# A change to a kernel

A Trainium2 kernel in raw Bass. Each change is traced through the code before it is run; then its result is given, and at the end why.

## The inputs

From the reference program:

~~~python
D_MODEL = 1024
BATCH = 1
SEQ = 512
DEPTH = 1
DEC_BATCH = 8
DEC_SEQ = 4
PAST_LEN = 4096
PAGE_SIZE = 128
GLA_HEADS = 4
GLA_DV = D_MODEL // (2 * GLA_HEADS)
GLA_DK = GLA_DV // 2
GLA_RANK = 16
GLA_TAU = 16.0
GLA_CHUNK = 64
GLA_WIDTH = GLA_HEADS * GLA_DV
NSA_HEADS = 8
NSA_KV_HEADS = 2
NSA_GROUP = NSA_HEADS // NSA_KV_HEADS
NSA_HEAD_DIM = D_MODEL // (2 * NSA_HEADS)
NSA_WIDTH = NSA_HEADS * NSA_HEAD_DIM
CMP_BLK = 32
CMP_STRIDE = 16
CMP_HIDDEN = 2 * NSA_HEAD_DIM
SLC_BLK = 64
SLC_TOP_N = 16
WINDOW = 512
NSA_QBLK = 64
FORCE_BONUS = 1e4
NEG = -1e30
MIX_WIDTH = GLA_WIDTH + NSA_WIDTH
D_FF = -(-8 * D_MODEL // (3 * 256)) * 256
ALPHA = (2 * DEPTH) ** 0.25
BETA = (8 * DEPTH) ** -0.25
KV_W = 2 * NSA_KV_HEADS * NSA_HEAD_DIM
IN_SIZES = (GLA_HEADS * GLA_DK, GLA_HEADS * GLA_DK, GLA_WIDTH, GLA_RANK, GLA_WIDTH,
            NSA_WIDTH, KV_W, KV_W, KV_W, 3 * NSA_HEADS)
IN_WIDTH = sum(IN_SIZES)
IN_SPLITS = tuple(int(v) for v in np.cumsum(IN_SIZES)[:-1])
~~~

The reference program's inputs, by name, type and shape:

~~~text
x_prompt: float32 [1, 512, 1024]
x_sample: float32 [8, 4, 1024]
state_gla: float32 [1, 8, 4, 64, 128]
cache_cmp_kv: float32 [1, 320, 128, 2, 2, 64]
cache_slc_kv: float32 [1, 320, 128, 2, 2, 64]
cache_win_kv: float32 [1, 8, 512, 2, 2, 64]
page_table: int32 [8, 32]
c_prompt: float32 [1, 1024]
c_sample: float32 [8, 1024]
ln_in_g: float32 [1024]
ln_in_b: float32 [1024]
w_ada: float32 [1, 1024, 6144]
b_ada: float32 [1, 6144]
w_in: float32 [1, 1024, 2856]
gla_w_a2: float32 [1, 16, 256]
gla_b_a: float32 [1, 256]
gla_norm_g: float32 [1, 128]
cmp_pe: float32 [1, 32, 2, 64]
cmp_w1: float32 [1, 2, 2048, 128]
cmp_b1: float32 [1, 2, 128]
cmp_w2: float32 [1, 2, 128, 64]
w_o: float32 [1, 1024, 1024]
ln1_g: float32 [1, 1024]
ln1_b: float32 [1, 1024]
w_ffn_in: float32 [1, 1024, 5632]
w_ffn_out: float32 [1, 2816, 1024]
ln2_g: float32 [1, 1024]
ln2_b: float32 [1, 1024]
~~~

## The kernel

This version passes the check below. Parts that the changes do not touch are left out, as marked.

~~~python
from contextlib import ExitStack
import concourse.bass as bass
from concourse import mybir
ALU = mybir.AluOpType
ACT = mybir.ActivationFunctionType
F32 = mybir.dt.float32
I32 = mybir.dt.int32
U32 = mybir.dt.uint32
AX = mybir.AxisListType
P = 128
D = 1024
KD = D // P
LP = 512
TT = LP // P
DB, DS = 8, 4
LS = DB * DS
NT = LP + LS
NC = 1 + DB
# ... lines 19 to 21 left out
GH, DK, DV = 4, 64, 128
RANK, TAU = 16, 16.0
CH = 32
NCH = LP // CH
NH, G, R, HD = 8, 2, 4, 64
ROWS = G * R * DS
KVW = 2 * G * HD
PAGES, PSZ = 32, 128
PAST = PAGES * PSZ
WIN = 512
SPAN = PAST // P
SEG = 16
# ... lines 34 to 36 left out
NCP = NSEGP - 1
HID = 128
JP = SEG // 2
# ... lines 40 to 42 left out
ZQG, ZKG, ZVG, ZRG, ZQN, ZKV = 0, 2, 4, 8, 12, 16
ZT = 22
MISC = RANK + 3 * NH
C_WIN, C_XW, C_XS, C_SLC, C_CMP = 0, WIN, WIN + DS, WIN + 2 * DS, WIN + 2 * DS + PAST
C_ALL = C_CMP + NCS + 1
# ... lines 48 to 58 stand in the diff
    (y_t, gla_p, gla_s, cmp_p, cmp_s, slc_p, slc_s, win_p, win_s) = out
    gate_scr = nc.dram_tensor("gate_scr", (LS, R, G, 3), F32, kind="Internal").ap()
    with ExitStack() as ctx:
        def sb(name, shape, dt=F32):
            return ctx.enter_context(nc.sbuf_tensor(name, shape, dt))
        sems = {}
        def sem(name):
            if name not in sems:
                sems[name] = ctx.enter_context(nc.semaphore(name))
            return sems[name]
        RX = sb("trunk", [P, KD * NT])
        RM = sb("mixreg", [P, KD * NT])
        RZ = sb("zreg", [P, ZT * NT])
        W1 = sb("w1", [P, 2, 2, JP, HID])
        RR = sb("ringreg", [P, RING * SLOT])
        RC = sb("creg", [P, SPAN * KVW])
        RS = sb("sreg", [P, SPAN * KVW + 4 * KVW])
        X = RX[:, :].rearrange("p (k t) -> p k t", k=KD)
        XC = RM[:, :].rearrange("p (k t) -> p k t", k=KD)
        MIXT = XC
        U = RC[:, 0:KD * NT].rearrange("p (k t) -> p k t", k=KD)
        SQ = RS[:, 0:KD * NT].rearrange("p (k t) -> p k t", k=KD)
        Z = RZ[:, :].rearrange("p (k t) -> p k t", k=ZT)
        HT = Z
        ring = [RR[:, s * SLOT:(s + 1) * SLOT] for s in range(RING)]
        wslot = [r.rearrange("p (k c) -> p k c", k=KD) for r in ring]
        wslot1 = [r.rearrange("p (k h c) -> p k h c", k=KD, h=2) for r in ring]
        wslot2 = [r[:, 0:KF // 2 * P].rearrange("p (k c) -> p k c", c=P) for r in ring]
        ident = sb("ident", [P, P])
        ones = sb("ones", [P, P])
        pen = sb("pen", [P, LP])
        mod = sb("mod", [P, 6, KD, NC])
        cs = sb("cs", [P, KD, NC])
        cth = sb("cth", [P, KD, NC])
        bada = sb("bada", [P, 6, KD])
        lnv = sb("lnv", [P, 6, KD])
        rstd = sb("rstd", [P, NT])
        w2 = sb("w2", [P, 2, HD])
        pe_t = sb("pe_t", [P, 2, 2, JP])
        cb1 = sb("cb1", [P, 2])
        cbias = sb("cbias", [P, 2])
        wa2 = sb("wa2", [RANK, GH * DK])
        ba = sb("ba", [P, 2])
        gng = sb("gng", [P, 1])
        zM = sb("zM", [MISC, NT])
        GT = sb("GT", [P, TT + 1, MISC])
        zS = sb("zS", [P, 8, LS])
        grow = sb("grow", [ROWS, DB, 3])
        ptab = sb("ptab", [P, DB], I32)
# ... lines 108 to 123 left out
        gdec = sb("gdec", [P, 2, NCH + DB])
        gares = sb("gares", [P, 2, NC])
        wpen = sb("wpen", [ROWS, WIN + 2 * DS])
        PS = ctx.enter_context(nc.psum_tensor("PS", [P, 8, 512], F32))
# ... lines 128 to 134 stand in the diff
        GW = 2 * NT
        LA, BC, DM, DL = (RR[:, i * GW:(i + 1) * GW].rearrange("p (h t) -> p h t", h=2) for i in range(4))
        ATT = RR[:, 2 * GW:2 * GW + 16 * P].rearrange("p (h t i) -> p h t i", h=GH, t=TT)
        SQG = RR[:, 0:GH * NT].rearrange("p (h t) -> p h t", h=GH)
# ... lines 139 to 142 left out
        TH = RC[:, 0:GH * NT].rearrange("p (h t) -> p h t", h=GH)
# ... lines 144 to 146 left out
        rmask = RC[:, 7552:7552 + NT]
# ... lines 148 to 169 left out
        SBV = SBF.rearrange("p (t c x) -> p t c x", t=SPAN, c=2)
        WBF = RS[:, SPAN * KVW:SPAN * KVW + 4 * KVW]
        WBV = WBF.rearrange("p (t c x) -> p t c x", t=4, c=2)
        XTS = RR[:, :].rearrange("p (u g n) -> p u g n", u=16, g=G)
        KT = RZ[:, 0:SPAN * P]
        KTW = RZ[:, 4096:4096 + WIN]
# ... lines 176 to 188 left out
        def matmul(o, lhsT, rhs, start, stop, **kw):
            return nc.tensor.matmul(o, lhsT, rhs, start=start, stop=stop, **kw)
        block = ctx.enter_context(nc.Block())
        @block.sync
        def _(sp):
            sp.dma_start(X, a["x_t"]).then_inc(sem("x_in"), 16)
            def stretch(src, base, count, views):
                full = count // RING
                with sp.Fori(0, full) as i:
                    for k in range(RING):
                        sp.wait_ge(sem("weights_used"), i * (2 * RING) + 2 * (base + k - RING + 1))
                        s = (base + k) % RING
                        sp.dma_start(views[s], src[bass.ds(i * RING + k, 1)].rearrange("o p x -> p (o x)")
                                     ).then_inc(sem(f"ring_full{s}"), 16)
                for n in range(base + full * RING, base + count):
                    sp.wait_ge(sem("weights_used"), 2 * (n - RING + 1))
                    sp.dma_start(views[n % RING], src[n - base]).then_inc(sem(f"ring_full{n % RING}"), 16)
            for n in range(RING):
                sp.dma_start(ring[n], a["w_ada"][n]).then_inc(sem(f"ring_full{n}"), 16)
# ... lines 208 to 218 stand in the diff
            for o, c in ((cmp_p, 512), (slc_p, 768), (win_p, 1024)):
                sp.dma_start(o.rearrange("(t p) c -> p t c", p=P), VT[:, 0:TT, c:c + KVW]).then_inc(sem("kv_out"), 16)
            for o, c in ((cmp_s, 512), (slc_s, 768)):
                sp.dma_start(o, VT[0:LS, TT, c:c + KVW]).then_inc(sem("kv_out"), 16)
# ... lines 223 to 227 left out
            sp.dma_start(gate_scr.rearrange("t r g j -> t (r g j)"), GT[0:LS, TT, RANK:MISC]).then_inc(sem("gate_out"), 16)
# ... lines 229 to 249 left out
            def batch(b, waited):
# ... lines 251 to 254 left out
                sp.dma_start(WBF, a["win"][bass.ds(b, 1)].rearrange("o (p t) c -> p (o t c)", p=P)).then_inc(sem("win_in"), 16)
                sp.dma_start(VX[:, 0, :], win_s[bass.ds(b, 1), WIN - DS:WIN, P:KVW].rearrange("o q c -> (o q) c")).then_inc(sem("win_in"), 16)
                sp.dma_start(VX[:, 1, :], slc_s.rearrange("(b q) c -> b q c", q=DS)[bass.ds(b, 1), :, P:KVW].rearrange("o q c -> (o q) c")).then_inc(sem("win_in"), 16)
            batch(0, False)
            with sp.Fori(1, DB) as b:
# ... lines 260 to 265 stand in the diff
            sp.dma_start(y_t, X).then_inc(sem("y_out"), 16)
            sp.wait_ge(sem("y_out"), 16)
# ... lines 268 to 285 stand in the diff
            fill(bmask[:, :], 1.0)
            fill(rsum[:, :], 0.0)
            fill(wpen[:, :], 0.0)
            fill(bpen[:, :], 0.0)
            fill(impA[:, :], 0.0)
            fill(qbd[:, :, :, :], 0.0)
            nsel = [0]
            def sel(t, op, base, pattern, cm, fillv):
                nsel[0] += 1
# ... lines 295 to 301 stand in the diff
            sel(smask[:, :], ALU.is_ge, 0, [[1, LS]], -1, 0.0)
            sel(bmask[:, :], ALU.is_ge, 0, [[-DS, DB]], 1, 0.0)
            for d in range(-(R - 1), R):
                sel(rsum[:, :], ALU.not_equal, DS * d, [[-1, ROWS]], 1, 1.0)
                sel(bmask[:, :], ALU.is_ge, DS - 1, [[DS, DB]], -1, 0.0)
            sel(bpen[:, :], ALU.not_equal, 0, [[1, NB]], 0, 1e4)
            sel(bpen[:, :], ALU.not_equal, -(NB - 1), [[1, NB]], 0, 1e4)
            sel(bpen[:, :], ALU.not_equal, -(NB - 2), [[1, NB]], 0, 1e4)
            nc.gpsimd.iota(pidx[:, :], pattern=[[0, 1]], base=0, channel_multiplier=1).then_inc(sem("pidx"), 1)
            pool.wait_ge(sem("pidx"), 1)
            sel(rsum[0:ROWS, 0:ROWS // 2], ALU.is_ge, ROWS // 2 - 1, [[0, ROWS // 2]], -1, 0.0)
            sel(rsum[0:ROWS, ROWS // 2:ROWS], ALU.is_ge, -(ROWS // 2), [[0, ROWS // 2]], 1, 0.0)
            pool.wait_ge(sem("pool_sel"), nsel[0])
            nc.gpsimd.memset(top8[:, :, :], 0.0).then_inc(sem("pool_consts"), 1)
            pool.wait_ge(sem("pool_consts"), 1)
            nc.gpsimd.memset(rmask, 1.0).then_inc(sem("rmask0"), 1)
            pool.wait_ge(sem("rmask0"), 1)
# ... lines 319 to 324 stand in the diff
            pool.wait_ge(sem("pcp0"), 1)
            nc.gpsimd.affine_select(out=pcp, in_=pcp, compare_op=ALU.is_ge, fill=NEG, base=-(2 * SEG - 1),
                                    pattern=[[P, TT], [-SEG, NCP]], channel_multiplier=1).then_inc(sem("pcp"), 1)
            pool.wait_ge(sem("pcp"), 1)
            pool.wait_ge(sem("segp_t"), 16)
            pool.wait_ge(sem("idx"), 1)
            for b in range(DB):
# ... lines 332 to 334 left out
                nc.gpsimd.indirect_dma_start(out=RC[:, :], out_offset=None, in_=a["cmp"],
                                             in_offset=bass.IndirectOffsetOnAxis(ap=idx[:, b:b + 1], axis=0)
# ... lines 337 to 342 left out
                nc.gpsimd.indirect_dma_start(out=SBF, out_offset=None, in_=a["slc"],
                                             in_offset=bass.IndirectOffsetOnAxis(ap=idx[:, b:b + 1], axis=0)
                                             ).then_inc(sem("slc_in"), 16)
        @block.tensor
        def _(pe):
            def ln_mean(base):
                for k in range(KD):
                    matmul(stat[0][:, 0:LP], ones[:, :], X[:, k, 0:LP], k == 0, k == KD - 1)
                    last = matmul(stat[0][:, LP:NT], ones[:, :], X[:, k, LP:NT], k == 0, k == KD - 1)
                last.then_inc(sem("ln_mean"), 1)
            def ln_var(nth):
                for k in range(KD):
                    pe.wait_ge(sem("ln_sq"), nth * KD + k + 1)
                    matmul(stat[1][:, 0:LP], ones[:, :], SQ[:, k, 0:LP], k == 0, k == KD - 1)
                    last = matmul(stat[1][:, LP:NT], ones[:, :], SQ[:, k, LP:NT], k == 0, k == KD - 1)
# ... lines 358 to 405 stand in the diff
                cols = slice(t * P, t * P + n)
                if t >= 2:
                    pe.wait_ge(sem("rows_ready"), 3 * (t - 1))
                bank = 4 * (t % 2)
                for q, z in enumerate(src):
                    last = nc.tensor.transpose(PS[0:n, bank + q // 4, (q % 4) * P:(q % 4 + 1) * P], Z[:, z, cols], ident[:, :])
                    if q == 3 or q == 7:
# ... lines 413 to 418 stand in the diff
                                  n == 0, n == 2 * JP - 1)
            last.then_inc(sem("pe_bias"), 1)
            for h in range(2):
                matmul(stat[h][:, 0:LP], wa2[:, h * P:(h + 1) * P], zM[0:RANK, 0:LP], True, True)
                matmul(stat[h][:, LP:NT], wa2[:, h * P:(h + 1) * P], zM[0:RANK, LP:NT], True, True).then_inc(sem("decay_x"), 1)
            pe.wait_ge(sem("gla_q"), 4)
            for h in range(GH):
# ... lines 426 to 431 left out
                last = matmul(PS[0:LS, h % 2, 256 + hp * LS:256 + (hp + 1) * LS],
                              E[1][lo:lo + DK, hp, LP:NT], E[0][lo:lo + DK, hp, LP:NT], True, True)
            last.then_inc(sem("gla_att"), 1)
            for h in range(2):
                for t in range(TT + 1):
                    n = P if t < TT else LS
                    last = nc.tensor.transpose(PS[0:n, 4 + t // 2, ((t % 2) * 2 + h) * P:((t % 2) * 2 + h + 1) * P],
                                               E[3][:, h, t * P:t * P + n], ident[:, :])
# ... lines 440 to 478 left out
            for h in range(GH):
# ... lines 480 to 485 left out
                matmul(dense[h % 2][:, LP:NT], ones[:, :], SQG[:, h, LP:NT], True, True).then_inc(sem("gla_ms"), 1)
# ... lines 487 to 610 left out
            def turn(b):
                nc.tensor.transpose(PS[:, 7, 3 * P:3 * P + ROWS], osb, ident[0:ROWS, 0:ROWS]).then_inc(sem("o_t"), 1)
            def batch(b, waited):
# ... lines 614 to 643 left out
                for n in range(9):
# ... lines 645 to 649 left out
                    for t in range(4):
                        src = SBV[:, 4 * n - 4 + t, 0, :] if n else WBV[:, t, 0, :]
# ... lines 652 to 669 left out
                for g in range(G):
                    for s in range(2):
                        n = P if s == 0 else NCS - P
                        last = matmul(PS[0:n, 4, s * P + g * HD:s * P + (g + 1) * HD],
                                      hgx[:, g * NCS + s * P:g * NCS + s * P + n], w2[:, 1, :], True, True)
                last.then_inc(sem("cmp_v"), 1)
            batch(0, False)
            with pe.Fori(1, DB) as b:
# ... lines 678 to 683 left out
            for k in range(N_O):
                slot_ready(S_O, 0, k)
                for f in range(2):
                    pe.wait_ge(sem("res_free"), 2 * k + f + 1)
# ... lines 688 to 694 stand in the diff
                    slot_ready(S_F1, i, k)
                    for f in range(2):
                        pe.wait_ge(sem("h_ready" if f else "gate_free"), i * RING + k + (2 if f else 1))
                        project(lambda c: wslot1[(S_F1 + k) % RING][:, c, f, :], f, U).then_inc(sem("weights_used"), 1)
            full = N_F1 // RING
            with pe.Fori(0, full) as i:
                ffn_in(i, range(RING))
            ffn_in(full, range(N_F1 - full * RING))
            pe.wait_ge(sem("h_ready"), N_F1 + 2)
            with pe.Fori(0, N_F2 // RING) as i:
                for k in range(RING):
                    f = k // 2
                    slot_ready(S_F2, i, k)
# ... lines 708 to 710 left out
                    for c in range(KF // 2):
                        h = (k % 2) * (KF // 2) + c
                        matmul(dense[f][:, 0:LP], w[:, c, :], HT[:, h, 0:LP], h == 0, h == KF - 1)
                        last = matmul(dense[f][:, LP:NT], w[:, c, :], HT[:, h, LP:NT], h == 0, h == KF - 1)
                    last.then_inc(sem("weights_used"), 2)
            pe.wait_ge(sem("x_res"), 2 * KD)
            ln_mean(2)
            ln_var(2)
        @block.scalar
        def _(act):
            step = [0]
            def link(ins):
                step[0] += 1
                ins.then_inc(sem("act_step"), 1)
                act.wait_ge(sem("act_step"), step[0])
            def ln_act(nth, g, last=False):
                for k in range(KD):
                    act.wait_ge(sem("ln_cent"), nth * KD + k + 1)
                    nc.scalar.activation(SQ[:, k, :], XC[:, k, :], ACT.Square).then_inc(sem("ln_sq"), 1)
                act.wait_ge(sem("ln_rec"), nth + 1)
                nc.scalar.activation(rstd[:, :], rstd[:, :], ACT.Sqrt).then_inc(sem("ln_rstd"), 1)
                for k in range(KD):
# ... lines 733 to 750 stand in the diff
                bank = 4 * (t % 2)
                for q, w in ((0, 512), (1, 512), (2, 256)):
                    act.wait_ge(sem("rows_t"), 3 * t + q + 1)
                    if q == 2:
                        nc.scalar.activation(GT[0:n, t, :], PS[0:n, bank + 2, 256:256 + MISC], ACT.Copy).then_inc(sem("gt"), 1)
                    nc.scalar.activation(VT[0:n, t, q * 512:q * 512 + w], PS[0:n, bank + q, 0:w], ACT.Copy).then_inc(sem("rows_ready"), 1)
            act.wait_ge(sem("gt"), TT + 1)
            nc.scalar.activation(GT[:, 0:TT, RANK:MISC], GT[:, 0:TT, RANK:MISC], ACT.Tanh, scale=0.5).then_inc(sem("gates_tanh"), 1)
            nc.scalar.activation(GT[0:LS, TT, RANK:MISC], GT[0:LS, TT, RANK:MISC], ACT.Tanh, scale=0.5).then_inc(sem("gates_tanh"), 1)
            for h in range(2):
                act.wait_ge(sem("decay_x"), h + 1)
                link(nc.scalar.activation(DM[:, h, :], stat[h], ACT.Abs, bias=ba[:, h:h + 1]))
            link(nc.scalar.activation(DL[:, :, :], DM[:, :, :], ACT.Exp, scale=-1.0))
            nc.scalar.activation(DM[:, :, :], DL[:, :, :], ACT.Ln, bias=1.0).then_inc(sem("decay_ln"), 1)
            act.wait_ge(sem("gla_sums"), 5)
            for n, (src, s) in enumerate(((DM, 1.0), (DM, -1.0), (BC, 1.0), (DL, 1.0))):
                nc.scalar.activation(E[n][:, :, :], src[:, :, :], ACT.Exp, scale=s / TAU).then_inc(sem("gla_exp"), 1)
# ... lines 768 to 772 left out
            for h in range(GH):
                nc.scalar.activation(MIXT[:, h, LP:NT], PS[:, 4 + h % 2, h * LS:(h + 1) * LS], ACT.Copy).then_inc(sem("gla_cp"), 1)
# ... lines 775 to 838 left out
            def batch(b, waited):
# ... lines 840 to 845 left out
                nc.scalar.activation(knew[:, :, :], zS[:, 4:6, bass.ds(b * DS, DS)], ACT.Copy).then_inc(sem("batch_q"), 1)
# ... lines 847 to 870 left out
                for n in range(9):
                    act.wait_ge(sem("kt_t"), b * 9 + n + 1)
                    dst = KT[:, (n - 1) * 512:n * 512] if n else KTW
                    nc.scalar.activation(dst, PS[:, n % 2, :], ACT.Copy).then_inc(sem("kt_ev"), 1)
# ... lines 875 to 881 left out
            with act.Fori(1, DB) as b:
# ... lines 883 to 885 left out
            for k in range(KD):
                nc.scalar.activation(X[:, k, :], X[:, k, :], ACT.Copy, scale=ALPHA).then_inc(sem("x_alpha"), 1)
            ln_act(1, 2)
            act.wait_ge(sem("ln_u"), 2 * (KD + 1))
            for k in range(KD):
                nc.scalar.activation(X[:, k, :], X[:, k, :], ACT.Copy, scale=ALPHA).then_inc(sem("x_alpha"), 1)
            def gate(i, n):
                for k in range(n):
                    act.wait_ge(sem("weights_used"), i * 8 + 2 * S_F1 + 2 * k + 1)
                    act.wait_ge(sem("h_ready"), i * RING + k + 1)
                    nc.scalar.activation(SQ[:, k % 2, :], dense[0], ACT.Tanh, scale=0.5).then_inc(sem("gate_th"), 1)
            full = N_F1 // RING
            with act.Fori(0, full) as i:
                gate(i, RING)
            gate(full, N_F1 - full * RING)
            ln_act(2, 4)
        @block.vector
        def _(dve):
            step = [0]
            def link(ins):
# ... lines 906 to 921 stand in the diff
                    dve.wait_ge(sem("ln_x"), nth * KD + k + 1)
                    nc.vector.tensor_scalar(U[:, k, 0:LP], X[:, k, 0:LP], mod[:, chunk + 1, k, 0:1], mod[:, chunk, k, 0:1],
                                            ALU.mult, ALU.add).then_inc(sem("ln_u"), 1)
                us = U[:, :, LP:NT].rearrange("p k (b q) -> p k b q", q=DS)
                xs = X[:, :, LP:NT].rearrange("p k (b q) -> p k b q", q=DS)
# ... lines 927 to 935 stand in the diff
            dve.sem_inc(sem("dense_free"), 2)
# ... lines 937 to 942 stand in the diff
            link(nc.vector.tensor_copy(pmodf[:, :], pmod[:, :]))
            nc.vector.tensor_scalar(idx[:, :], ptab[:, :], 4.0, None, ALU.mult).then_inc(sem("idx4"), 1)
            dve.wait_ge(sem("idx4"), 1)
            nc.vector.tensor_scalar(idx[:, :], idx[:, :], pmodf[:, 0:1], None, ALU.add).then_inc(sem("idx"), 1)
            dve.wait_ge(sem("pool_consts"), 1)
            for q in range(DS):
                link(nc.vector.tensor_scalar(smx[:, 0, 0:1], pmodf[0:ROWS, 0:1], float(q), NEG, ALU.is_ge, ALU.mult))
                link(nc.vector.tensor_copy(wpen[:, q * P:q * P + 1], smx[:, 0, 0:1]))
                link(nc.vector.tensor_scalar(smx[:, 0, 1:2], pmodf[0:ROWS, 0:1], float(q), NEG, ALU.is_lt, ALU.mult))
                link(nc.vector.tensor_copy(wpen[:, WIN + q:WIN + q + 1], smx[:, 0, 1:2]))
                link(nc.vector.tensor_copy(wpen[:, WIN + DS + q:WIN + DS + q + 1], smx[:, 0, 1:2]))
# ... lines 954 to 984 stand in the diff
            nc.vector.tensor_scalar(GT[0:LS, TT, RANK:MISC], GT[0:LS, TT, RANK:MISC], 0.5, 0.5, ALU.mult, ALU.add).then_inc(sem("gates_ready"), 1)
            dve.wait_ge(sem("pe_bias"), 1)
            nc.vector.tensor_tensor(cbias[:, :], PS[:, 6, 0:2], cb1[:, :], ALU.add).then_inc(sem("cbias"), 1)
            dve.wait_ge(sem("decay_ln"), 1)
            for h in range(2):
                link(nc.vector.tensor_scalar(LA[:, h, :], stat[h], ba[:, h:h + 1], 0.0, ALU.add, ALU.min))
            link(nc.vector.tensor_tensor(LA[:, :, :], LA[:, :, :], DM[:, :, :], ALU.subtract))
            dve.wait_ge(sem("rmask"), 2)
            for h in range(2):
                link(nc.vector.tensor_tensor_scan(BC[:, h, :], rmask, LA[:, h, :], 0.0, ALU.mult, ALU.add))
            nc.vector.memset(S0P[:, 0, :], 0.0).then_inc(sem("gla_sums"), 1)
            nc.vector.memset(S1[:, 0, :], 0.0)
            for lo, hi, n, w in ((0, LP, NCH, CH), (LP, NT, DB, DS)):
                b4 = BC[:, :, lo:hi].rearrange("p h (c i) -> p h c i", i=w)
                shp4 = [P, 2, n, w]
                nc.vector.tensor_tensor(DM[:, :, lo:hi].rearrange("p h (c i) -> p h c i", i=w), b4,
                                        b4[:, :, :, w // 2 - 1:w // 2].to_broadcast(shp4), ALU.subtract).then_inc(sem("gla_sums"), 1)
                nc.vector.tensor_tensor(DL[:, :, lo:hi].rearrange("p h (c i) -> p h c i", i=w),
                                        b4[:, :, :, w - 1:w].to_broadcast(shp4), b4, ALU.subtract).then_inc(sem("gla_sums"), 1)
# ... lines 1004 to 1007 left out
            nc.vector.tensor_copy(decs, E[2][:, :, LP + DS - 1:NT:DS]).then_inc(sem("gla_dec"), 1)
# ... lines 1009 to 1015 left out
            for h2 in range(2):
                for c in range(4):
                    rows = slice(c * CH, (c + 1) * CH)
                    nc.vector.tensor_tensor(
                        RR[rows, 2 * GW:2 * GW + 16 * P].rearrange("p (a b t i) -> p a b t i", a=2, b=2, t=TT)[:, :, h2, :, rows],
                        PS[rows, h2, 0:256].rearrange("p (a t i) -> p a t i", a=2, t=TT),
                        gmask[rows, :].unsqueeze(1).unsqueeze(1).to_broadcast([CH, 2, TT, CH]), ALU.mult).then_inc(sem("gla_attm"), 1)
                nc.vector.tensor_tensor(ATTS.rearrange("p (a b) i -> p a b i", b=2)[:, :, h2, :],
                                        PS[0:LS, h2, 256:256 + 2 * LS].rearrange("p (a i) -> p a i", a=2),
                                        smask[:, :].unsqueeze(1).to_broadcast([LS, 2, LS]), ALU.mult).then_inc(sem("gla_attm"), 1)
# ... lines 1026 to 1032 left out
            for h in range(GH):
                if h >= 1:
                    dve.wait_ge(sem("gla_us"), h)
                nc.vector.tensor_tensor(VMB, VT[0:LS, TT, h * DV:(h + 1) * DV].unsqueeze(1).to_broadcast([LS, DB, DV]),
                                        bmask[:, :].unsqueeze(2).to_broadcast([LS, DB, DV]), ALU.mult).then_inc(sem("gla_vm"), 1)
# ... lines 1038 to 1047 left out
            for h in range(GH):
# ... lines 1049 to 1051 left out
                nc.vector.reciprocal(SQG[:, h, :], SQG[:, h, :]).then_inc(sem("gla_rec"), 1)
# ... lines 1053 to 1077 left out
            nc.vector.tensor_tensor(by_tile, by_tile, pcst[:, 0, :].unsqueeze(2).to_broadcast(tiles_), ALU.subtract).then_inc(sem("nsa_cx"), 1)
# ... lines 1079 to 1087 left out
            nc.vector.tensor_tensor(by_tile, by_tile, pcst[:, 2, :].unsqueeze(2).to_broadcast(tiles_), ALU.mult).then_inc(sem("nsa_cp"), 1)
# ... lines 1089 to 1093 left out
            base = step[0]
            PER = 2 + 16 * 5
            with dve.Fori(0, R // 2) as i:
                count = [0]
                def lk(ins):
                    count[0] += 1
                    ins.then_inc(sem("dve_step"), 1)
                    dve.wait_ge(sem("dve_step"), i * PER + base + count[0])
# ... lines 1102 to 1140 left out
            for r in range(R):
                nc.vector.tensor_scalar(zS[:, r, :], Z[:, ZQN + r, LP:NT], HD ** -0.5, None, ALU.mult).then_inc(sem("zs"), 1)
            nc.vector.tensor_copy(zS[:, 4, :], Z[:, ZKV + 4, LP:NT]).then_inc(sem("zs"), 1)
            nc.vector.tensor_copy(zS[:, 5, :], Z[:, ZKV + 2, LP:NT]).then_inc(sem("zs"), 1)
# ... lines 1145 to 1270 left out
            with dve.Fori(1, DB) as b:
# ... lines 1272 to 1279 left out
            for f in range(KD):
                dve.wait_ge(sem("weights_used"), 2 * S_O + f + 1)
                if f:
                    dve.wait_ge(sem("x_res"), f)
                ga = mod[:, 2, f, :]
                x = X[:, f, :]
                nc.vector.scalar_tensor_tensor(out=x[:, 0:LP], in0=dense[f % 2][:, 0:LP], scalar=ga[:, 0:1], in1=x[:, 0:LP],
                                               op0=ALU.mult, op1=ALU.add)
                t = rstd[:, 0:LS].rearrange("p (b q) -> p b q", q=DS)
                nc.vector.tensor_tensor(t, dense[f % 2][:, LP:NT].rearrange("p (b q) -> p b q", q=DS),
                                        ga[:, 1:NC].unsqueeze(2).to_broadcast([P, DB, DS]), ALU.mult).then_inc(sem("res_free"), 1)
# ... lines 1291 to 1297 stand in the diff
                for k in range(n):
                    dve.wait_ge(sem("gate_th"), i * RING + k + 1)
                    th = SQ[:, k % 2, :]
                    nc.vector.scalar_tensor_tensor(out=th, in0=th, scalar=1.0, in1=dense[0], op0=ALU.add, op1=ALU.mult).then_inc(sem("gate_free"), 1)
                    dve.wait_ge(sem("gate_free"), i * RING + k + 2)
                    dve.wait_ge(sem("weights_used"), i * 8 + 2 * S_F1 + 2 * k + 2)
                    nc.vector.scalar_tensor_tensor(out=HT[:, bass.ds(i * RING + k, 1), :].rearrange("p o t -> p (o t)"), in0=dense[1],
                                                   scalar=0.5, in1=th, op0=ALU.mult, op1=ALU.mult).then_inc(sem("h_ready"), 1)
            full = N_F1 // RING
            with dve.Fori(0, full) as i:
                hidden(i, RING)
            hidden(full, N_F1 - full * RING)
            dve.wait_ge(sem("x_alpha"), 2 * KD)
            with dve.Fori(0, KD // 2) as i:
                for f in range(2):
                    nc.vector.tensor_copy(gares[:, f, :], mod[:, 5, bass.ds(i * 2 + f, 1), :].rearrange("p o c -> p (o c)")).then_inc(sem("gares"), 1)
                    dve.wait_ge(sem("gares"), i * 2 + f + 1)
                    ga = gares[:, f, :]
                    dve.wait_ge(sem("weights_used"), i * 8 + 2 * S_F2 + 4 * (f + 1))
                    dve.wait_ge(sem("x_res"), i * 2 + KD + f)
                    x = X[:, bass.ds(i * 2 + f, 1), :].rearrange("p o t -> p (o t)")
                    nc.vector.scalar_tensor_tensor(out=x[:, 0:LP], in0=dense[f][:, 0:LP], scalar=ga[:, 0:1], in1=x[:, 0:LP],
                                                   op0=ALU.mult, op1=ALU.add)
                    t = rstd[:, 0:LS].rearrange("p (b q) -> p b q", q=DS)
                    nc.vector.tensor_tensor(t, dense[f][:, LP:NT].rearrange("p (b q) -> p b q", q=DS),
                                            ga[:, 1:NC].unsqueeze(2).to_broadcast([P, DB, DS]), ALU.mult).then_inc(sem("res_free"), 1)
                    dve.wait_ge(sem("res_free"), i * 2 + KD + f + 3)
                    nc.vector.tensor_tensor(x[:, LP:NT], x[:, LP:NT], rstd[:, 0:LS], ALU.add).then_inc(sem("x_res"), 1)
# ... lines 1326 to 1328 left out
def kernel(**inputs):
# ... lines 1330 to 1341 left out
    w_in = v["w_in"][0]
# ... lines 1343 to 1355 left out
        "w_ada": tiles(v["w_ada"][0], 2), "b_ada": vec(v["b_ada"][0]).reshape(P, 6, KD),
        "lnv": np.stack([vec(v[n].reshape(-1)) for n in ("ln_in_g", "ln_in_b", "ln1_g", "ln1_b", "ln2_g", "ln2_b")], 1),
        "w_in": tiles(w_main, 2), "w_misc": w_misc.reshape(KD, P, MISC).transpose(1, 0, 2).reshape(P, -1),
# ... lines 1359 to 1383 left out
~~~

## The check

Each version is built for the chip and then run in the instruction-level simulator with its race detector on. The run must end, and the outputs must be finite and agree with the reference within bounds. A version can fail by a data race, a semaphore race, a deadlock, NaN or inf, wrong values, a read of memory that it has not written, or a refusal by the build. The simulator fills memory that was never written with NaN and refuses most reads of bytes that still belong to an earlier tile.

## Change 1, to the kernel above

~~~diff
--- before.py
+++ after.py
@@ -48,11 +48,12 @@
 NPT = 4 + SPAN + 2 + 2
 PART = (DS + PAST) // 4
 RING, SLOT = 4, 2 * P * KD
-N_ADA1, N_IN, N_ADA2, N_O, N_F1, N_F2 = 8, 12, 16, 4, 22, 16
+N_ADA1, N_IN, N_ADA3, N_O, N_F1, N_F2 = 8, 12, 4, 4, 22, 16
 S_IN = N_ADA1
-S_ADA2 = S_IN + N_IN
-S_O = S_ADA2 + N_ADA2
-S_F1 = S_O + N_O
+TURNS = N_IN // RING
+S_O = S_IN + 2 * N_IN
+S_ADA3 = S_O + N_O
+S_F1 = S_ADA3 + N_ADA3
 S_F2 = S_F1 + N_F1
 S_END = S_F2 + N_F2
 def build(nc, a, out):
@@ -128,7 +129,9 @@
         PF = PS[:, :, :].rearrange("p b c -> p (b c)")
         dense = [PF[:, (4 + 2 * b) * 512:(4 + 2 * b) * 512 + NT] for b in range(2)]
         stat = [PF[:, 2 * b * 512:2 * b * 512 + NT] for b in range(2)]
-        pmods = PS[:, 4, 0:KD * NC].rearrange("p (k c) -> p k c", k=KD)
+        def pmods(bank):
+            return PS[:, bank, 0:KD * NC].rearrange("p (k c) -> p k c", k=KD)
+        ada_rows = [RS[0:NC, 4352 + b * 2 * P:4352 + (b + 1) * 2 * P] for b in range(2)]
         VW = DV * GH + 3 * KVW
         VT = RS[:, 0:(TT + 1) * VW].rearrange("p (t c) -> p t c", t=TT + 1)
         S1 = RS[:, (TT + 1) * VW:(TT + 1) * VW + (NCH + 1) * P].rearrange("p (c v) -> p c v", c=NCH + 1)
@@ -208,11 +211,20 @@
             for n in range(RING, N_ADA1):
                 sp.wait_ge(sem("weights_used"), 2 * (n - RING + 1))
                 sp.dma_start(ring[n % RING], a["w_ada"][n]).then_inc(sem(f"ring_full{n % RING}"), 16)
-            stretch(a["w_in"], S_IN, N_IN - 1, ring)
-            n = S_IN + N_IN - 1
+            def turn_loads(i, slots):
+                for k in slots:
+                    for src, n in ((a["w_in"], S_IN + 2 * k), (a["w_ada"][N_ADA1:], S_IN + 2 * k + 1)):
+                        sp.wait_ge(sem("weights_used"), i * 16 + 2 * (n - RING + 1))
+                        sp.dma_start(ring[n % RING], src[bass.ds(i * RING + k, 1)].rearrange("o p x -> p (o x)")
+                                     ).then_inc(sem(f"ring_full{n % RING}"), 16)
+            with sp.Fori(0, TURNS - 1) as i:
+                turn_loads(i, range(RING))
+            turn_loads(TURNS - 1, range(RING - 1))
+            n = S_IN + 2 * N_IN - 2
             sp.wait_ge(sem("weights_used"), 2 * (n - RING + 1))
             sp.dma_start(ring[n % RING][:, 0:KD * MISC], a["w_misc"]).then_inc(sem(f"ring_full{n % RING}"), 16)
-            stretch(a["w_ada"][N_ADA1:], S_ADA2, N_ADA2, ring)
+            sp.wait_ge(sem("weights_used"), 2 * (n - RING + 2))
+            sp.dma_start(ring[(n + 1) % RING], a["w_ada"][N_ADA1 + N_IN - 1]).then_inc(sem(f"ring_full{(n + 1) % RING}"), 16)
             sp.wait_ge(sem("weights_used"), 2 * S_O)
             sp.dma_start(S0, a["state"]).then_inc(sem("s0_in"), 16)
             sp.wait_ge(sem("rows_ready"), 3 * (TT + 1))
@@ -260,6 +272,7 @@
                 batch(b, True)
             sp.wait_ge(sem("cmp_mm"), 16 * DB)
             stretch(a["w_o"], S_O, N_O, ring)
+            stretch(a["w_ada"][N_ADA1 + N_IN:], S_ADA3, N_ADA3, ring)
             stretch(a["w_f1"], S_F1, N_F1, ring)
             stretch(a["w_f2"], S_F2, N_F2, [r[:, 0:KF // 2 * P] for r in ring])
             sp.wait_ge(sem("ln_x"), 3 * KD)
@@ -268,18 +281,21 @@
             sp.wait_ge(sem("winc_out"), 16)
         @block.gpsimd
         def _(pool):
-            small = ((lnv, a["lnv"]), (cs, a["c_t"]), (bada, a["b_ada"]), (pe_t, a["pe"]), (cb1, a["b1"]), (w2, a["w2"]),
-                     (wa2, a["wa2"]), (ba, a["ba"]), (gng, a["gng"]), (W1, a["w1"]))
-            for dst, src in small:
-                pool.dma_start(dst[:], src).then_inc(sem("consts_in"), 16)
-            pool.dma_start(ptab[:, :], a["ptab"].unsqueeze(1).to_broadcast([PAGES, 4, DB])).then_inc(sem("ptab_in"), 16)
             nset = [0]
             def fill(t, v):
                 nset[0] += 1
                 nc.gpsimd.memset(t, v).then_inc(sem("pool_set"), 1)
                 pool.wait_ge(sem("pool_set"), nset[0])
             fill(ident[:, :], 0.0)
+            nc.gpsimd.affine_select(out=ident[:, :], in_=ident[:, :], compare_op=ALU.not_equal, fill=1.0, base=0, pattern=[[-1, P]],
+                                    channel_multiplier=1).then_inc(sem("ident_ready"), 1)
             fill(ones[:, :], 1.0 / D)
+            small = ((lnv, a["lnv"]), (cs, a["c_t"]), (bada, a["b_ada"]), (pe_t, a["pe"]), (cb1, a["b1"]), (w2, a["w2"]),
+                     (wa2, a["wa2"]), (ba, a["ba"]), (gng, a["gng"]))
+            for dst, src in small:
+                pool.dma_start(dst[:], src).then_inc(sem("consts_in"), 16)
+            pool.dma_start(ptab[:, :], a["ptab"].unsqueeze(1).to_broadcast([PAGES, 4, DB])).then_inc(sem("ptab_in"), 16)
+            pool.wait_ge(sem("ident_ready"), 1)
             fill(pen[:, :], 0.0)
             fill(gmask[:, :], 1.0)
             fill(smask[:, :], 1.0)
@@ -295,7 +311,6 @@
                 nc.gpsimd.affine_select(out=t, in_=t, compare_op=op, fill=fillv, base=base, pattern=pattern,
                                         channel_multiplier=cm).then_inc(sem("pool_sel"), 1)
                 pool.wait_ge(sem("pool_sel"), nsel[0])
-            sel(ident[:, :], ALU.not_equal, 0, [[-1, P]], 1, 1.0)
             sel(pen[:, LP - P:LP], ALU.is_ge, 0, [[-1, P]], 1, NEG)
             for c in range(4):
                 sel(gmask[32 * c:32 * c + 32, :], ALU.is_ge, 0, [[1, CH]], -1, 0.0)
@@ -319,6 +334,8 @@
             nc.gpsimd.memset(rmask[:, 0:LP].rearrange("p (c i) -> p c i", i=CH)[:, :, 0:1], 0.0).then_inc(sem("rmask"), 1)
             pool.wait_ge(sem("rmask"), 1)
             nc.gpsimd.memset(rmask[:, LP:NT].rearrange("p (c i) -> p c i", i=DS)[:, :, 0:1], 0.0).then_inc(sem("rmask"), 1)
+            pool.wait_ge(sem("ln_mean"), 1)
+            pool.dma_start(W1[:], a["w1"]).then_inc(sem("w1_in"), 16)
             pool.wait_ge(sem("gla_done"), GH)
             pool.wait_ge(sem("gla_out"), 64)
             nc.gpsimd.memset(pcp, 0.0).then_inc(sem("pcp0"), 1)
@@ -358,48 +375,67 @@
                 last.then_inc(sem("ln_var"), 1)
             def slot_ready(base, i, k):
                 pe.wait_ge(sem(f"ring_full{(base + k) % RING}"), i * 16 + 16 * ((base + k) // RING + 1))
-            def ada(base, i, nth):
-                pe.wait_ge(sem("mod_free"), nth)
-                for k in range(RING):
-                    slot_ready(base, i, k)
-                    for f in range(2):
-                        for c in range(KD):
-                            last = matmul(pmods[:, 2 * k + f, :], wslot[(base + k) % RING][:, c, f * P:(f + 1) * P],
-                                          cs[:, c, :], c == 0, c == KD - 1)
-                        last.then_inc(sem("weights_used"), 1)
+            def slot_ready_in_turn(n, i):
+                pe.wait_ge(sem(f"ring_full{n % RING}"), i * 32 + 16 * (n // RING + 1))
+            def ada(n, a_, bank, i=0):
+                if a_ >= 2 or not isinstance(i, int):
+                    pe.wait_ge(sem("ada_row"), i * 4 + a_ - 1)
+                for c in range(KD):
+                    last = matmul(PS[0:NC, bank + a_ % 2, 0:2 * P], cs[:, c, :], wslot[n % RING][:, c, :], c == 0, c == KD - 1)
+                last.then_inc(sem("weights_used"), 2)
+            def ada_turn(a_, bank):
+                k = a_ % 4
+                for f in range(2):
+                    last = nc.tensor.transpose(pmods(bank)[:, 2 * k + f, :], ada_rows[a_ % 2][:, f * P:(f + 1) * P], ident[0:NC, 0:NC])
+                last.then_inc(sem("ada_t"), 1)
             def project(w, b, src, m=P):
                 for k in range(KD):
                     matmul(dense[b][0:m, 0:LP], w(k), src[:, k, 0:LP], k == 0, k == KD - 1)
                     last = matmul(dense[b][0:m, LP:NT], w(k), src[:, k, LP:NT], k == 0, k == KD - 1)
                 return last
-            pe.wait_ge(sem("pool_consts"), 1)
+            pe.wait_ge(sem("ident_ready"), 1)
+            pe.wait_ge(sem("pool_set"), 2)
             pe.wait_ge(sem("x_in"), 16)
             ln_mean(0)
             pe.wait_ge(sem("silu_c"), 1)
-            ada(0, 0, 1)
-            ln_var(0)
-            ada(RING, 0, 2)
+            for k in range(N_ADA1 + 1):
+                if k < N_ADA1:
+                    slot_ready(k, 0, 0)
+                    ada(k, k, 6)
+                if k == 1:
+                    ln_var(0)
+                if k >= 1:
+                    pe.wait_ge(sem("ada_row"), k)
+                    ada_turn(k - 1, 4 + (k - 1) // 4)
             pe.wait_ge(sem("ln_u"), KD + 1)
-            full = (N_IN - 1) // RING
-            def in_tiles(i, slots):
-                for k in slots:
-                    slot_ready(S_IN, i, k)
-                    for f in range(2):
-                        pe.wait_ge(sem("dense_free"), i * 8 + 2 * k + f + 1)
-                        project(lambda c: wslot[(S_IN + k) % RING][:, c, f * P:(f + 1) * P], f, U
-                                ).then_inc(sem("weights_used"), 1)
-            with pe.Fori(0, full) as i:
-                in_tiles(i, range(RING))
-            in_tiles(full, range(N_IN - 1 - full * RING))
-            n = S_IN + N_IN - 1
-            slot_ready(n, 0, 0)
-            pe.wait_ge(sem("dense_free"), ZT + 1)
-            wm = ring[n % RING][:, 0:KD * MISC].rearrange("p (k c) -> p k c", k=KD)
-            project(lambda c: wm[:, c, :], 0, U, MISC).then_inc(sem("weights_used"), 2)
+            def in_turn(i, first, last_turn):
+                for k in range(RING):
+                    n = S_IN + 2 * k
+                    slot_ready_in_turn(n, i)
+                    if last_turn and k == RING - 1:
+                        pe.wait_ge(sem("dense_free"), ZT + 1)
+                        wm = ring[n % RING][:, 0:KD * MISC].rearrange("p (k c) -> p k c", k=KD)
+                        project(lambda c: wm[:, c, :], 0, U, MISC).then_inc(sem("weights_used"), 2)
+                    else:
+                        for f in range(2):
+                            pe.wait_ge(sem("dense_free"), i * 8 + 2 * k + f + 1)
+                            project(lambda c: wslot[n % RING][:, c, f * P:(f + 1) * P], f, U).then_inc(sem("weights_used"), 1)
+                    slot_ready_in_turn(n + 1, i)
+                    if k:
+                        pe.wait_ge(sem("ada_row"), i * 4 + N_ADA1 + k)
+                        if k == 1:
+                            pe.wait_ge(sem("mod_free"), i + 3)
+                    ada(n + 1, k + N_ADA1, 0, i)
+                    if k:
+                        ada_turn(k - 1, 2)
+                pe.wait_ge(sem("ada_row"), i * 4 + N_ADA1 + 4)
+                nc.tensor.transpose(PS[:, 3, 0:P], ident[:, :], ident[:, :])
+                ada_turn(3, 2)
+            with pe.Fori(0, TURNS - 1) as i:
+                in_turn(i, False, False)
+            in_turn(TURNS - 1, False, True)
             pe.wait_ge(sem("dense_free"), ZT + 1 + 2)
-            with pe.Fori(0, N_ADA2 // RING) as i:
-                ada(S_ADA2, i, i + 3)
-            pe.wait_ge(sem("mod_free"), 7)
+            pe.wait_ge(sem("mod_free"), 6)
             src = [ZVG + i for i in range(4)] + [ZKV + i for i in range(6)]
             for t in range(TT + 1):
                 n = P if t < TT else LS
@@ -413,6 +449,7 @@
                         last.then_inc(sem("rows_t"), 1)
                 nc.tensor.transpose(PS[0:n, bank + 2, 256:256 + MISC], zM[:, cols], ident[0:MISC, 0:MISC]).then_inc(sem("rows_t"), 1)
             pe.wait_ge(sem("rows_ready"), 3 * (TT + 1))
+            pe.wait_ge(sem("w1_in"), 16)
             for c in range(2):
                 for n in range(2 * JP):
                     last = matmul(PS[:, 6, c:c + 1], W1[:, c, n // JP, n % JP, :], pe_t[:, c, n // JP, n % JP:n % JP + 1],
@@ -688,7 +725,16 @@
                     project(lambda c: wslot[(S_O + k) % RING][:, c, f * P:(f + 1) * P], f, MIXT).then_inc(sem("weights_used"), 1)
             pe.wait_ge(sem("x_res"), KD)
             ln_mean(1)
-            ln_var(1)
+            first = N_ADA1 + N_IN
+            for k in range(5):
+                if k < 4:
+                    slot_ready(S_ADA3 + k, 0, 0)
+                    ada(S_ADA3 + k, first + k, 6)
+                if k == 1:
+                    ln_var(1)
+                if k >= 1:
+                    pe.wait_ge(sem("ada_row"), first + k)
+                    ada_turn(first + k - 1, 0)
             pe.wait_ge(sem("ln_u"), 2 * (KD + 1))
             def ffn_in(i, slots):
                 for k in slots:
@@ -733,18 +779,17 @@
                     act.wait_ge(sem("ln_h"), nth * KD + k + 1)
                     nc.scalar.activation(X[:, k, :], XC[:, k, :], ACT.Identity, bias=lnv[:, 2 * nth + 1, k:k + 1],
                                          scale=lnv[:, 2 * nth, k:k + 1]).then_inc(sem("ln_x"), 1)
-            act.wait_ge(sem("consts_in"), 160)
+            act.wait_ge(sem("consts_in"), 144)
             nc.scalar.activation(cth[:, :, :], cs[:, :, :], ACT.Tanh, scale=0.5).then_inc(sem("c_tanh"), 1)
             ln_act(0, 0)
             def copy_tiles(i, n):
                 for t in range(n):
-                    act.wait_ge(sem("weights_used"), i * 8 + 2 * S_IN + t + 1)
+                    act.wait_ge(sem("weights_used"), i * 16 + 2 * (S_IN + t // 2 * 2) + t % 2 + 1)
                     nc.scalar.activation(Z[:, bass.ds(i * 8 + t, 1), :].rearrange("p o t -> p (o t)"), dense[t % 2], ACT.Copy).then_inc(sem("dense_free"), 1)
-            full = (N_IN - 1) // RING
-            with act.Fori(0, full) as i:
+            with act.Fori(0, TURNS - 1) as i:
                 copy_tiles(i, 8)
-            copy_tiles(full, ZT - 8 * full)
-            act.wait_ge(sem("weights_used"), 2 * S_ADA2)
+            copy_tiles(TURNS - 1, 6)
+            act.wait_ge(sem("weights_used"), 2 * (S_IN + 2 * N_IN - 2) + 2)
             nc.scalar.activation(zM[:, :], dense[0][0:MISC, :], ACT.Copy).then_inc(sem("dense_free"), 1)
             for t in range(TT + 1):
                 n = P if t < TT else LS
@@ -906,16 +951,28 @@
                 step[0] += 1
                 ins.then_inc(sem("dve_step"), 1)
                 dve.wait_ge(sem("dve_step"), step[0])
-            def ln_dve(nth, chunk):
+            def ada_row(a_, n, bank, i=0):
+                dve.wait_ge(sem("weights_used"), i * 16 + 2 * n + 2)
+                if a_ >= 2 or not isinstance(i, int):
+                    dve.wait_ge(sem("ada_t"), i * 4 + a_ - 1)
+                nc.vector.tensor_copy(ada_rows[a_ % 2], PS[0:NC, bank + a_ % 2, 0:2 * P]).then_inc(sem("ada_row"), 1)
+            def ln_dve(nth, chunk, between=None):
                 dve.wait_ge(sem("ln_mean"), nth + 1)
                 for k in range(KD):
                     nc.vector.tensor_tensor(XC[:, k, :], X[:, k, :], stat[0], ALU.subtract).then_inc(sem("ln_cent"), 1)
+                if between:
+                    between(0)
+                    between(1)
                 dve.wait_ge(sem("ln_var"), nth + 1)
                 link(nc.vector.tensor_scalar(rstd[:, :], stat[1], 1e-5, None, ALU.add))
                 nc.vector.reciprocal(rstd[:, :], rstd[:, :]).then_inc(sem("ln_rec"), 1)
+                if between:
+                    between(2)
                 dve.wait_ge(sem("ln_rstd"), nth + 1)
                 for k in range(KD):
                     nc.vector.tensor_tensor(XC[:, k, :], XC[:, k, :], rstd[:, :], ALU.mult).then_inc(sem("ln_h"), 1)
+                if between:
+                    between(3)
                 if chunk is None:
                     return
                 for k in range(KD):
@@ -927,9 +984,9 @@
                 shp = [P, KD, DB, DS]
                 link(nc.vector.tensor_tensor(us, xs, mod[:, chunk + 1, :, 1:NC].unsqueeze(3).to_broadcast(shp), ALU.mult))
                 nc.vector.tensor_tensor(us, us, mod[:, chunk, :, 1:NC].unsqueeze(3).to_broadcast(shp), ALU.add).then_inc(sem("ln_u"), 1)
-            def mod_copy(i, base, c):
-                dve.wait_ge(sem("weights_used"), i * 8 + base)
-                nc.vector.tensor_tensor(mod[:, bass.ds(c, 1), :, :].rearrange("p o k c -> p (o k) c"), pmods,
+            def mod_copy(i, t, c, bank):
+                dve.wait_ge(sem("ada_t"), i * 4 + t)
+                nc.vector.tensor_tensor(mod[:, bass.ds(c, 1), :, :].rearrange("p o k c -> p (o k) c"), pmods(bank),
                                         bada[:, bass.ds(c, 1), :].rearrange("p o k -> p (o k)").unsqueeze(2).to_broadcast([P, KD, NC]),
                                         ALU.add).then_inc(sem("mod_free"), 1)
             dve.sem_inc(sem("mod_free"), 1)
@@ -937,6 +994,34 @@
             dve.wait_ge(sem("c_tanh"), 1)
             link(nc.vector.scalar_tensor_tensor(out=cth[:, :, :], in0=cth[:, :, :], scalar=1.0, in1=cs[:, :, :], op0=ALU.add, op1=ALU.mult))
             nc.vector.tensor_scalar(cs[:, :, :], cth[:, :, :], 0.5, None, ALU.mult).then_inc(sem("silu_c"), 1)
+            dve.wait_ge(sem("ln_mean"), 1)
+            for k in range(KD):
+                nc.vector.tensor_tensor(XC[:, k, :], X[:, k, :], stat[0], ALU.subtract).then_inc(sem("ln_cent"), 1)
+            ada_row(0, 0, 6)
+            ada_row(1, 1, 6)
+            dve.wait_ge(sem("ln_var"), 1)
+            link(nc.vector.tensor_scalar(rstd[:, :], stat[1], 1e-5, None, ALU.add))
+            nc.vector.reciprocal(rstd[:, :], rstd[:, :]).then_inc(sem("ln_rec"), 1)
+            ada_row(2, 2, 6)
+            dve.wait_ge(sem("ln_rstd"), 1)
+            for k in range(KD):
+                nc.vector.tensor_tensor(XC[:, k, :], XC[:, k, :], rstd[:, :], ALU.mult).then_inc(sem("ln_h"), 1)
+            for k in range(3, N_ADA1):
+                ada_row(k, k, 6)
+                if k == 5:
+                    mod_copy(0, 4, 0, 4)
+            mod_copy(0, 8, 1, 5)
+            dve.wait_ge(sem("mod_free"), 3)
+            link(nc.vector.tensor_scalar(mod[:, 1, :, :], mod[:, 1, :, :], 1.0, None, ALU.add))
+            for k in range(KD):
+                dve.wait_ge(sem("ln_x"), k + 1)
+                nc.vector.tensor_scalar(U[:, k, 0:LP], X[:, k, 0:LP], mod[:, 1, k, 0:1], mod[:, 0, k, 0:1],
+                                        ALU.mult, ALU.add).then_inc(sem("ln_u"), 1)
+            us = U[:, :, LP:NT].rearrange("p k (b q) -> p k b q", q=DS)
+            xs = X[:, :, LP:NT].rearrange("p k (b q) -> p k b q", q=DS)
+            shp = [P, KD, DB, DS]
+            link(nc.vector.tensor_tensor(us, xs, mod[:, 1, :, 1:NC].unsqueeze(3).to_broadcast(shp), ALU.mult))
+            nc.vector.tensor_tensor(us, us, mod[:, 0, :, 1:NC].unsqueeze(3).to_broadcast(shp), ALU.add).then_inc(sem("ln_u"), 1)
             dve.wait_ge(sem("pidx"), 1)
             dve.wait_ge(sem("ptab_in"), 16)
             link(nc.vector.tensor_single_scalar(pmod[:, :], pidx[:, :], 3, op=ALU.bitwise_and))
@@ -954,31 +1039,14 @@
             link(nc.vector.tensor_copy(VMB[:, :, 0:DS], bmask[:, :].unsqueeze(2).to_broadcast([LS, DB, DS])))
             link(nc.vector.tensor_tensor(smask[:, :].rearrange("p (b q) -> p b q", q=DS), smask[:, :].rearrange("p (b q) -> p b q", q=DS),
                                          VMB[:, :, 0:DS], ALU.mult))
-            dve.wait_ge(sem("ln_mean"), 1)
-            for k in range(KD):
-                nc.vector.tensor_tensor(XC[:, k, :], X[:, k, :], stat[0], ALU.subtract).then_inc(sem("ln_cent"), 1)
-            mod_copy(0, 8, 0)
-            dve.wait_ge(sem("ln_var"), 1)
-            link(nc.vector.tensor_scalar(rstd[:, :], stat[1], 1e-5, None, ALU.add))
-            nc.vector.reciprocal(rstd[:, :], rstd[:, :]).then_inc(sem("ln_rec"), 1)
-            dve.wait_ge(sem("ln_rstd"), 1)
-            for k in range(KD):
-                nc.vector.tensor_tensor(XC[:, k, :], XC[:, k, :], rstd[:, :], ALU.mult).then_inc(sem("ln_h"), 1)
-            mod_copy(0, 16, 1)
-            dve.wait_ge(sem("mod_free"), 3)
-            link(nc.vector.tensor_scalar(mod[:, 1, :, :], mod[:, 1, :, :], 1.0, None, ALU.add))
-            for k in range(KD):
-                dve.wait_ge(sem("ln_x"), k + 1)
-                nc.vector.tensor_scalar(U[:, k, 0:LP], X[:, k, 0:LP], mod[:, 1, k, 0:1], mod[:, 0, k, 0:1],
-                                        ALU.mult, ALU.add).then_inc(sem("ln_u"), 1)
-            us = U[:, :, LP:NT].rearrange("p k (b q) -> p k b q", q=DS)
-            xs = X[:, :, LP:NT].rearrange("p k (b q) -> p k b q", q=DS)
-            shp = [P, KD, DB, DS]
-            link(nc.vector.tensor_tensor(us, xs, mod[:, 1, :, 1:NC].unsqueeze(3).to_broadcast(shp), ALU.mult))
-            nc.vector.tensor_tensor(us, us, mod[:, 0, :, 1:NC].unsqueeze(3).to_broadcast(shp), ALU.add).then_inc(sem("ln_u"), 1)
-            with dve.Fori(0, N_ADA2 // RING) as i:
-                mod_copy(i, 2 * S_ADA2 + 8, i + 2)
-            dve.wait_ge(sem("mod_free"), 7)
+            def turn_rows(i):
+                for k in range(4):
+                    ada_row(N_ADA1 + k, S_IN + 2 * k + 1, 0, i)
+                mod_copy(i, N_ADA1 + 4, i + 2, 2)
+            with dve.Fori(0, TURNS - 1) as i:
+                turn_rows(i)
+            turn_rows(TURNS - 1)
+            dve.wait_ge(sem("mod_free"), 6)
             link(nc.vector.tensor_scalar(mod[:, 4, :, :], mod[:, 4, :, :], 1.0, None, ALU.add))
             dve.wait_ge(sem("gates_tanh"), 2)
             link(nc.vector.tensor_scalar(GT[:, 0:TT, RANK:MISC], GT[:, 0:TT, RANK:MISC], 0.5, 0.5, ALU.mult, ALU.add))
@@ -1291,7 +1359,9 @@
                 dve.wait_ge(sem("res_free"), f + 3)
                 nc.vector.tensor_tensor(x[:, LP:NT], x[:, LP:NT], rstd[:, 0:LS], ALU.add).then_inc(sem("x_res"), 1)
             dve.wait_ge(sem("x_res"), KD)
-            ln_dve(1, 3)
+            ln_dve(1, 3, lambda k: ada_row(N_ADA1 + N_IN + k, S_ADA3 + k, 6))
+            mod_copy(0, N_ADA1 + N_IN + 4, 5, 0)
+            dve.wait_ge(sem("mod_free"), 7)
             dve.sem_inc(sem("gate_free"), 1)
             dve.sem_inc(sem("h_ready"), 2)
             def hidden(i, n):
~~~

### Trace

1. Hunks in order.
- Constants: S_IN=8, TURNS=3, S_O=8+24=32, S_ADA3=36, S_F1=40, S_F2=62; w_ada tiles are now 8+12+4=24.
- `pmods(bank)` and `ada_rows` (RS columns 4352..4864, partitions 0..8) are new.
- SP interleaves w_in and w_ada tiles in the ring, and loads the last four w_ada tiles after w_o.
- Pool builds `ident` and `ones` first (`ident_ready`), issues nine constant DMAs, and loads W1 later (`w1_in`).
- PE computes [9, 256] rows in banks 6/7 or 0/1 and transposes them to `pmods` in bank 4, 5, 2 or 0 (`ada_row`, `ada_t`).
- ACT has new `weights_used` thresholds and consts_in 144.
- DVE copies rows and moves its constant block behind the first LN.

2. Startup. `fill(ident)` brings `pool_set` to 1 and is waited for, so the `affine_select` is ordered after it. `fill(ones)` brings it to 2 and touches other bytes. PE waits `ident_ready` 1 and `pool_set` 2; every fill is waited for by Pool before the next, so value 2 means exactly these two. `consts_in`: lnv, cs, bada, pe_t, cb1, w2, wa2, ba, gng is nine, 144, matching ACT. PE no longer waits `pool_consts`, so who orders rsum, bmask and qbd for later users? DVE waits `pool_consts` before its turn rows, and PE waits `mod_free` 6, which DVE raises after that. W1 is read only after `pe.wait_ge(sem("w1_in"), 16)`. Pool's `ln_mean` wait needs PE, which needs only x_in and the two early Pool signals; no cycle.

3. Ring. Slot n reuses slot n-4, so the load needs 2*(n-3). Turn 0, k=0: n=8 waits 10, n=9 waits 12. Turn 1, k=0: 16+10=26, slot 16, needing 2*13=26. The last turn loads k=0..2 (slots 24..29), w_in indices 8..10; w_misc goes to n=30 with wait 54; w_ada[19] goes to slot 31 with wait 2*28=56. `slot_ready_in_turn`: eight slots per turn use each ring slot twice, 32 per turn; slot 8 needs 16*3=48, slots 0 and 4 giving 32 before. Slots 32..35 wait 58..64, slots 36..39 wait 66..72 and become ready at 160. From 40 on the numbering equals the old S_F1, so the untouched waits hold.

4. First adaLN pass. `ada(k, k, 6)`: stationary cs[:, c, :] is [128, 9], moving is [128, 256], output [9, 256] fp32, 1 KiB of one bank. The transpose takes [9, 128] with a 9x9 identity into [128, 9]; all legal and starting at partition 0. At k=0 row 0 goes to bank 6; k=1 row 1 to bank 7; then `ln_var(0)`. Can DVE block it? DVE does the eight `ln_cent`, then rows 0 and 1 (`weights_used` 2 and 4), both already issued by PE ahead of ln_var. ACT's squares depend only on ln_cent. Then PE waits `ada_row` 1 and transposes into bank 4. k=2: `ada_row` >= 1, so bank 6 was read. DVE row 2 waits `ada_t` >= 1, given after ln_var. k=7 waits `ada_row` 6; the k=8 trip waits 8 and finishes bank 5. `mod_copy(0, 4, 0, 4)` reads bank 4 when `ada_t` is 4, while PE has moved to bank 5. No cycle appears.

5. Banks handed to the projections. dense[0] is banks 4 and 5, dense[1] 6 and 7. PE waits `ln_u` KD+1, raised after DVE waited `mod_free` 3 (1+2), so both pmods reads finished; rows 6 and 7 were covered by `ada_row` 8.

6. Turns. Tile t=8i+2k+f needs `dense_free` t+1; the wait is exactly i*8+2k+f+1. ACT's t=0 waits 17, t=1 waits 18, t=2 waits 21: slots 8, 8, 10, right. The misc project ends at 62; ACT waits 2*30+2=62. `ada(n+1, k+8, 0, i)` waits 4i+7+k, meaning row a-2 has left its bank. At k>=1 the wait for 4i+8+k covers the row about to be transposed. DVE: row k of turn i waits 16i+2*(9+2k)+2 and `ada_t` 4i+7+k, freeing `ada_rows[k % 2]`. At turn 1, k=0: 4+7=11 transposes, and turn 0 ended with 12. Banks 0 and 1 held stat[0], read before ln_u.

7. Could bank 2 be overwritten while DVE reads it? `mod_copy` of turn i waits `ada_t` 4i+12 and raises `mod_free` to i+4; PE before the first transpose of turn i+1 waits i+1+3. Last turn gives 6, which PE waits before the row transposes take banks 0..2. The extra `nc.tensor.transpose(PS[:, 3, 0:P], ...)` writes bank 3 only; the stat[1] tail there was read before ln_u, and nothing reads the dummy. Chunks written are i+2 = 2, 3, 4, and chunk 4 gets its +1 after 6.

8. SBUF aliasing. SQ ends at RS column 4352, where `ada_rows` begins. VT (5*1280=6400 columns) overlaps it: row tile 3 covers 3840..5120. ACT writes there after `rows_t`, which PE raises after the ada transposes in order; the Trainium skill's PSUM page says matmuls start and complete in program order. So the overlap is ordered.

9. The moved constant block writes `VMB`, whose placement is in left-out lines. It now runs while PE reads U = RC[0:4352] and the ring fills RR. Known: VMB is live beside VT and S1, filling RS to 8576 of 9216, so its 1024 columns do not fit there. RR was already the ring at the old place. RC holds TH 0..2176 and `rmask` from 7552. A place inside U would be a race; the printed lines neither show nor exclude it. The other targets (wpen, idx, smask, and pmod, pmodf, smx) gain no new neighbour.

10. Last pass. After `x_res` KD, dense[1] is free. ada(36+k, 20+k, 6) waits `ada_row` 19+k; 20 rows exist. Rows 20 and 21 are copied after ln_cent, before DVE waits ln_var, and PE issues both adas before ln_var. `ada_turn` into bank 0 comes after ln_var, whose `ln_sq` follows every stat[0] read. Row 22 waits `ada_t` 21, row 23 waits 22; `mod_copy(0, 24, 5, 0)` matches 8+12+4 and raises `mod_free` to 7. PE's last wait is `ada_row` 24 before banks 6/7 serve ffn_in. The RS rows lie in the old SBF, whose PE reads precede the `weights_used` that DVE waits for. Bank 0 is written again by ln_mean(2), after FFN `x_res` and so after the copy.

11. Weighing. Every count, bank and buffer handover printed closes, and no wait cycle was found. The riskiest new access is the bank-2 transposes of the next turn against DVE's `mod_copy`, closed by `pe.wait_ge(sem("mod_free"), i + 3)`. The residual doubt is the moved block's unseen `VMB` location. The forecast is that the version passes.

Verdict before the run: it passes the check (chance of passing: 84 in 100).

### Result

The version passed the check.

## Why change 1 passed

A near version failed with a data race:

~~~text
PsumBankConflict: PSUM bank conflict (core 0): DVE READ(PS) and the earlier PE WRITE(PS) both use PSUM bank 2, partitions 0-31, and nothing orders them: the earlier instruction is PE instruction #613 and engine DVE is only synchronized with PE instructions through #603.
Prior Instruction I-1159 :  PE Matmult out=[dt.float32@PS_set+1152:[[4096, 128], [1, 128]]] in=[dt.float32@ident_set:[[128, 128], [1, 128]], dt.float32@zreg_set+11424:[[11968, 128], [1, 128]]] start_tensor_calc=True stop_tensor_calc=True is_transpose=True tile_size=(128, 128) tile_position=(0, 0) 
[cut]
~~~

From that version to this one:

~~~diff
--- before.py
+++ after.py
@@ -436,4 +436,5 @@
             in_turn(TURNS - 1, False, True)
             pe.wait_ge(sem("dense_free"), ZT + 1 + 2)
+            pe.wait_ge(sem("mod_free"), 6)
             src = [ZVG + i for i in range(4)] + [ZKV + i for i in range(6)]
             for t in range(TT + 1):
~~~

The likeliest place to break is PSUM bank 2 at the end of the turns. In the last turn `ada_turn(3, 2)` completes `pmods(2)`, and DVE's `mod_copy(i, N_ADA1 + 4, i + 2, 2)` reads it. PE then starts the row transposes, whose t=0 tiles fill banks 0 to 2.

The near version kept only `pe.wait_ge(sem("dense_free"), ZT + 1 + 2)`. Apart from the two that DVE adds at the start, ACT raises that semaphore, and none of ACT's waits up to there covers DVE's last `mod_copy`: the last is for `weights_used` 62, which PE raises before the `ada_t` that this `mod_copy` waits for. The message's write is at PS column 1152, which is bank 2 column 128, from zreg column 11424 = 21 × 544. That is q=9 of t=0, z = ZKV+5. DVE is synchronized only through #603. #613 is ten PE instructions later, which fits q=0 to 9 following the last `ada_t` transpose. The part of the message shown does not print the reader's instruction; the last `mod_copy` is the DVE read of bank 2 that waits for that transpose, and the added wait is on the semaphore it raises.

`pe.wait_ge(sem("mod_free"), 6)` closes it: 1 from `sem_inc`, 2 from the first pass, 3 from the turns. Banks 0 and 1 were already safe through `ada_row`. Between turns, `mod_free` i + 3 does the same work. The deciding rule, two engines on one bank must be ordered, is in the message and in the Trainium skill's PSUM page. The kernel before the change had `mod_free` 7 at this place.

On a chip. No chip run of this version is shown, and a pass in the simulator leaves that open.

The trace in hindsight. The forecast was right. Step 7 decided it: it counts `mod_free` to 6 after the last turn and says PE waits for that before the row transposes take banks 0..2, which is exactly the line missing from the near version. Step 11 ranked the sibling wait, `i + 3` between turns, as the riskiest; the near run tested the final one.

Step 9 left `VMB`'s place open because its definition is in left-out lines; the pass settles that for the simulator only. Step 10 placed SBF over the `ada_rows` columns without a printed definition.

To carry over. When a change turns a PSUM bank into a looped scratch, check the wait for its reader after the last trip as well as between trips: the next phase's first write to that bank must be ordered after that read, as by a wait on the reader's own semaphore; another engine's semaphore that says nothing of the read does not do.
